# Reworked start of layer 0: merged gain and frequency load, halved first weight block, low parts of the first weight blocks on the vector engine, earlier rotary angles

A Trainium2 kernel in raw Bass, reviewed for correctness before it was run.

## The reference

~~~python
import jax, jax.numpy as jnp
from jax import lax
import numpy as np
D_MODEL = 1024
BATCH = 1
SEQ = 512
DEPTH = 2
N_MEM = 256
EPS = 1e-6
D_MIX = D_MODEL
MLA_HEADS = 8
MLA_NOPE = 64
MLA_ROPE = 32
MLA_V = 64
Q_LORA = 256
KV_LORA = 128
ROPE_THETA = 10000.0
Q_BLOCK = 128
MLA_WIDTH = MLA_HEADS * MLA_V
SG_HEADS = 8
SG_WIDTH = D_MIX - MLA_WIDTH
SG_HEAD_DIM = SG_WIDTH // SG_HEADS
CHUNK = 128
MEM_HEADS = 4
MEM_HEAD_DIM = D_MODEL // MEM_HEADS
D_FF = 2816
CONV_W = 3
IN_COLS = Q_LORA + KV_LORA + MLA_ROPE + 2 * SG_WIDTH
kernel_name = "hybrid_mla_gmlp_memory_convffn_encoder"
def rmsnorm(x, g):
    xf = x.astype(jnp.float32)
    y = xf * lax.rsqrt(jnp.mean(xf * xf, axis=-1, keepdims=True) + EPS)
    return (y * g.astype(jnp.float32)).astype(x.dtype)
def layernorm(x, g, b):
    xf = x.astype(jnp.float32)
    mu = jnp.mean(xf, axis=-1, keepdims=True)
    xc = xf - mu
    var = jnp.mean(xc * xc, axis=-1, keepdims=True)
    y = xc * lax.rsqrt(var + EPS) * g.astype(jnp.float32) + b.astype(jnp.float32)
    return y.astype(x.dtype)
def rope_tables(positions):
    half = MLA_ROPE // 2
    inv_freq = ROPE_THETA ** (-jnp.arange(half, dtype=jnp.float32) / half)
    ang = positions.astype(jnp.float32)[..., None] * inv_freq
    return jnp.cos(ang), jnp.sin(ang)
def apply_rope(x, cos, sin):
    x1, x2 = jnp.split(x, 2, axis=-1)
    c = cos.astype(x.dtype)
    s = sin.astype(x.dtype)
    return jnp.concatenate([x1 * c - x2 * s, x2 * c + x1 * s], axis=-1)
def mla_mixer(h_q, h_kv, k_pe, cos, sin, q_norm_g, w_uq, kv_norm_g, w_ukv):
    B, S, _ = h_q.shape
    q = (rmsnorm(h_q, q_norm_g) @ w_uq).reshape(B, S, MLA_HEADS, MLA_NOPE + MLA_ROPE)
    q_nope = q[..., :MLA_NOPE]
    q_pe = apply_rope(q[..., MLA_NOPE:], cos[:, :, None, :], sin[:, :, None, :])
    kv = (rmsnorm(h_kv, kv_norm_g) @ w_ukv).reshape(B, S, MLA_HEADS, MLA_NOPE + MLA_V)
    k_nope = kv[..., :MLA_NOPE]
    v = kv[..., MLA_NOPE:]
    k_pe = apply_rope(k_pe, cos, sin)
    scale = (MLA_NOPE + MLA_ROPE) ** -0.5
    nb = S // Q_BLOCK
    qn_blk = q_nope.reshape(B, nb, Q_BLOCK, MLA_HEADS, MLA_NOPE).transpose(1, 0, 2, 3, 4)
    qp_blk = q_pe.reshape(B, nb, Q_BLOCK, MLA_HEADS, MLA_ROPE).transpose(1, 0, 2, 3, 4)
    def attend(blk):
        qn, qp = blk
        s = (jnp.einsum('bqhd,bkhd->bhqk', qn, k_nope)
             + jnp.einsum('bqhr,bkr->bhqk', qp, k_pe))
        p = jax.nn.softmax(s.astype(jnp.float32) * scale, axis=-1).astype(v.dtype)
        return jnp.einsum('bhqk,bkhd->bqhd', p, v)
    o = lax.map(attend, (qn_blk, qp_blk))
    return o.transpose(1, 0, 2, 3, 4).reshape(B, S, MLA_WIDTH)
def spatial_gating_mixer(h_sg, ln_g, ln_b, w_s, b_s):
    B, S, _ = h_sg.shape
    z = jax.nn.gelu(h_sg)
    u, v = z[..., :SG_WIDTH], z[..., SG_WIDTH:]
    v = layernorm(v, ln_g, ln_b)
    nc = S // CHUNK
    v = v.reshape(B, nc, CHUNK, SG_HEADS, SG_HEAD_DIM)
    mixed = (jnp.einsum('hij,bcjhd->bcihd', w_s, v)
             + b_s.T[None, None, :, :, None])
    return u * mixed.reshape(B, S, SG_WIDTH)
def memory_attention(h, mem_h, w_mq, w_mkv, w_mo):
    B, S, _ = h.shape
    q = (h @ w_mq).reshape(B, S, MEM_HEADS, MEM_HEAD_DIM)
    kv = (mem_h @ w_mkv).reshape(B, -1, 2, MEM_HEADS, MEM_HEAD_DIM)
    k, v = kv[:, :, 0], kv[:, :, 1]
    s = jnp.einsum('bqhd,bmhd->bhqm', q, k).astype(jnp.float32) * (MEM_HEAD_DIM ** -0.5)
    p = jax.nn.softmax(s, axis=-1).astype(v.dtype)
    o = jnp.einsum('bhqm,bmhd->bqhd', p, v).reshape(B, S, D_MODEL)
    return o @ w_mo
def conv_ffn(h, w_up, conv_w, conv_b, w_down):
    S = h.shape[1]
    a = h @ w_up
    pad = CONV_W // 2
    ap = jnp.pad(a, ((0, 0), (pad, pad), (0, 0)))
    a = sum(ap[:, k:k + S] * conv_w[k] for k in range(CONV_W)) + conv_b
    g, up = jnp.split(a, 2, axis=-1)
    return (jax.nn.silu(g) * up) @ w_down
def setup_inputs(seed: int = 0) -> dict:
    key = jax.random.key(seed)
    ks = jax.random.split(key, 32)
    def nrm(k, shape, scale):
        return jax.random.normal(k, shape, jnp.float32) * scale
    def gain(k, shape):
        return 1.0 + 0.02 * jax.random.normal(k, shape, jnp.float32)
    L = DEPTH
    x = nrm(ks[0], (BATCH, SEQ, D_MODEL), 1.0)
    mem = nrm(ks[1], (BATCH, N_MEM, D_MODEL), 1.0)
    positions = (jnp.arange(SEQ, dtype=jnp.int32)[None, :]
                 + jax.random.randint(ks[2], (BATCH, 1), 0, 4096, dtype=jnp.int32))
    return {
        "x": x,
        "mem": mem,
        "positions": positions,
        "norm_mix_g": gain(ks[3], (L, D_MODEL)),
        "w_in": nrm(ks[4], (L, D_MODEL, IN_COLS), D_MODEL ** -0.5),
        "q_norm_g": gain(ks[5], (L, Q_LORA)),
        "w_uq": nrm(ks[6], (L, Q_LORA, MLA_HEADS * (MLA_NOPE + MLA_ROPE)), Q_LORA ** -0.5),
        "kv_norm_g": gain(ks[7], (L, KV_LORA)),
        "w_ukv": nrm(ks[8], (L, KV_LORA, MLA_HEADS * (MLA_NOPE + MLA_V)), KV_LORA ** -0.5),
        "sg_ln_g": gain(ks[9], (L, SG_WIDTH)),
        "sg_ln_b": nrm(ks[10], (L, SG_WIDTH), 0.02),
        "sg_w_s": nrm(ks[11], (L, SG_HEADS, CHUNK, CHUNK), 0.5 * CHUNK ** -0.5),
        "sg_b_s": gain(ks[12], (L, SG_HEADS, CHUNK)),
        "out_norm_mla_g": gain(ks[13], (L, MLA_WIDTH)),
        "out_norm_sg_g": gain(ks[14], (L, SG_WIDTH)),
        "w_out": nrm(ks[15], (L, D_MIX, D_MODEL), D_MIX ** -0.5),
        "norm_mem_g": gain(ks[16], (L, D_MODEL)),
        "mem_norm_g": gain(ks[17], (L, D_MODEL)),
        "w_mq": nrm(ks[18], (L, D_MODEL, D_MODEL), D_MODEL ** -0.5),
        "w_mkv": nrm(ks[19], (L, D_MODEL, 2 * D_MODEL), D_MODEL ** -0.5),
        "w_mo": nrm(ks[20], (L, D_MODEL, D_MODEL), D_MODEL ** -0.5),
        "norm_ffn_g": gain(ks[21], (L, D_MODEL)),
        "w_up": nrm(ks[22], (L, D_MODEL, 2 * D_FF), D_MODEL ** -0.5),
        "conv_w": nrm(ks[23], (L, CONV_W, 2 * D_FF), CONV_W ** -0.5),
        "conv_b": nrm(ks[24], (L, 2 * D_FF), 0.02),
        "w_down": nrm(ks[25], (L, D_FF, D_MODEL), D_FF ** -0.5),
        "final_norm_g": gain(ks[26], (D_MODEL,)),
    }
def reference(x, mem, positions, norm_mix_g, w_in, q_norm_g, w_uq, kv_norm_g, w_ukv,
              sg_ln_g, sg_ln_b, sg_w_s, sg_b_s, out_norm_mla_g, out_norm_sg_g, w_out,
              norm_mem_g, mem_norm_g, w_mq, w_mkv, w_mo, norm_ffn_g, w_up, conv_w,
              conv_b, w_down, final_norm_g):
    cos, sin = rope_tables(positions)
    c1 = Q_LORA
    c2 = c1 + KV_LORA
    c3 = c2 + MLA_ROPE
    for l in range(DEPTH):
        h = rmsnorm(x, norm_mix_g[l])
        proj = h @ w_in[l]
        h_q, h_kv, k_pe, h_sg = proj[..., :c1], proj[..., c1:c2], proj[..., c2:c3], proj[..., c3:]
        o_mla = mla_mixer(h_q, h_kv, k_pe, cos, sin, q_norm_g[l], w_uq[l], kv_norm_g[l], w_ukv[l])
        o_sg = spatial_gating_mixer(h_sg, sg_ln_g[l], sg_ln_b[l], sg_w_s[l], sg_b_s[l])
        o = jnp.concatenate([rmsnorm(o_mla, out_norm_mla_g[l]),
                             rmsnorm(o_sg, out_norm_sg_g[l])], axis=-1)
        x = x + o @ w_out[l]
        h = rmsnorm(x, norm_mem_g[l])
        m = rmsnorm(mem, mem_norm_g[l])
        x = x + memory_attention(h, m, w_mq[l], w_mkv[l], w_mo[l])
        h = rmsnorm(x, norm_ffn_g[l])
        x = x + conv_ffn(h, w_up[l], conv_w[l], conv_b[l], w_down[l])
    return rmsnorm(x, final_norm_g)
_drawn_inputs = setup_inputs
def setup_inputs(seed=0):
    import zlib
    import numpy as np
    out = dict(_drawn_inputs(seed))
    spreads = {}
    factors = {'q_norm_g': 5.062,
     'sg_ln_g': 8.0,
     'sg_ln_b': 8.0,
     'sg_b_s': 4.974,
     'out_norm_mla_g': 3.748,
     'out_norm_sg_g': 3.893,
     'norm_mem_g': 8.0,
     'mem_norm_g': 8.0,
     'norm_ffn_g': 3.752,
     'conv_b': 3.656,
     'final_norm_g': 2.814}
    for name, (base, spread) in spreads.items():
        noise = np.random.default_rng([zlib.crc32(name.encode()), seed]).standard_normal(out[name].shape)
        drawn = base * np.exp(spread * noise) if base else spread * noise
        out[name] = __import__('jax').numpy.asarray(drawn.astype(out[name].dtype))
    for name, factor in factors.items():
        out[name] = (out[name] * factor).astype(out[name].dtype)
    return out
~~~

## The kernel before

This version passed the check below.

Parts that the change does not touch are left out, as marked.

~~~python
import numpy as np
from contextlib import ExitStack
import concourse.bass as bass
from concourse import mybir
F32 = mybir.dt.float32
F32R = mybir.dt.float32r
I32 = mybir.dt.int32
ALU = mybir.AluOpType
ACT = mybir.ActivationFunctionType
AXX = mybir.AxisListType.X
P = 128
DEPTH, SEQ, D, N_MEM = 2, 512, 1024, 256
KD = D // P
TT = SEQ // P
EPS = 1e-6
HEADS, NOPE, ROPE, VD = 8, 64, 32, 64
QK = NOPE + ROPE
Q_LORA, KV_LORA = 256, 128
SG, SG_HEADS, SG_HD = 512, 8, 64
MEM_HEADS, MEM_HD = 4, 256
MT = N_MEM // P
D_FF = 2816
FT = D_FF // P
SCALE = float(QK) ** -0.5
MEM_SCALE = float(MEM_HD) ** -0.5
BLK = 1024
RAW, SPLIT = 4, 4
AHEAD = 3
B_LAT = 0
B_U = B_LAT + 4
B_WV = B_U + 4
B_V = B_WV + 2
B_HEAD = (B_WV + 1, B_V + 4, B_V + 5, B_V + 7)
B_WS = B_V + 6
B_OUT = B_V + 8
B_MK = B_OUT + 8
B_MV = B_MK + 8
B_MQ = B_MV + 8
B_MO = B_MQ + 8
B_UP = (B_MO + 8, B_MO + 8 + 24 + 12)
B_DN = (B_UP[0] + 24, B_UP[1] + 20)
GROUPS = (6, 5)
EARLY = 2
WARM = 16
BLOCKS = B_DN[1] + 10
assert BLOCKS % SPLIT == 0 and BLOCKS % RAW == 0
MIX, NQ, NKV, MLA, MTOK, MEM, FFN = range(7)
NORM_TILES = (8, 2, 1, 4, 8, 8, 8)
NORM_DIM = (D, Q_LORA, KV_LORA, HEADS * VD, D, D, D)
NORM_COLS = (SEQ, SEQ, SEQ, SEQ, N_MEM, SEQ, SEQ)
N_NORMS = len(NORM_TILES)
WIDE = {m: i for i, m in enumerate((MIX, NKV, NQ, MLA, MTOK, FFN))}
TOK = {m: i for i, m in enumerate((MIX, MEM))}
TILE0 = tuple(sum(NORM_TILES[:m]) for m in range(N_NORMS + 1))
ADD0 = tuple(sum(n - 1 for n in NORM_TILES[:m]) for m in range(N_NORMS + 1))
Y_TILES = tuple(0 if m in (MIX, NQ, MEM, FFN) else n for m, n in enumerate(NORM_TILES))
Y0 = tuple(sum(Y_TILES[:m]) for m in range(N_NORMS + 1))
G_MIX, G_Q, G_KV, G_MLA, G_SG, G_MTOK, G_MEM, G_FFN = 0, 8, 10, 11, 15, 19, 27, 35
C_BS = 43
C_W0, C_W1, C_W2, C_B = 51, 95, 139, 183
NPAR = 227
GAIN = (G_MIX, G_Q, G_KV, G_MLA, G_MTOK, G_MEM, G_FFN)
TWO_PI = 2 * np.pi
PI_A = 6.28125
PI_B = float(np.float32(np.round((TWO_PI - PI_A) * 2 ** 20) / 2 ** 20))
PI_C = float(np.float32(TWO_PI - PI_A - PI_B))
ROUND = 1.5 * 2.0 ** 23
PI_IN = 3.1415925
STAT_STEPS = ((0, 1), (0, 2), (0, 3), (1, 0))
ROOT_STEP = (1, 1)
NORM_STEPS = ((1, 2), (2, 0), (2, 2), (3, 0))
SPLIT_STEPS = ((1, 3), (2, 1), (2, 3), (3, 1))
MIX_STEPS = ((3, 2), (3, 3), (4, 2), (4, 3))
GATED_STEPS = ((5, 0), (5, 1), (5, 2), (5, 3))
GATED_ROOT = (6, 0)
SCALED_STEPS = {(6, 1): (0,), (6, 2): (1, 2), (6, 3): (3,)}
SQUARE_STEPS = ((4, 3), (5, 3), (7, 2))
ADD_STEPS = ((6, 1), (7, 3))
class Signal:
    def __init__(self, ctx, nc, name, per_layer, start=0):
        self.sem = ctx.enter_context(nc.semaphore(name))
        self.per_layer, self.start = per_layer, start
    def at(self, layer, n, later=0):
        return layer * self.per_layer + (n + self.start + later * self.per_layer)
def encoder_program(nc, blocks_d, xT_d, memT_d, pos_d, par_d, ln_d, fin_d, freq_d, out_d):
    with ExitStack() as ctx:
        def sb(name, shape, dt=F32):
            return ctx.enter_context(nc.sbuf_tensor(name, shape, dt))
        def sig(name, per_layer, start=0):
            return Signal(ctx, nc, name, per_layer, start)
        x = sb("x", [P, KD, SEQ])
        h_hi = sb("h_hi", [P, KD, SEQ], F32R)
        h_lo = sb("h_lo", [P, KD, SEQ], F32R)
        raw = sb("raw", [P, RAW, BLK])
        w_hi = sb("w_hi", [P, SPLIT, BLK], F32R)
        w_lo = sb("w_lo", [P, SPLIT, BLK], F32R)
        arena = sb("arena", [P, 32, SEQ], F32R)
        work = sb("work", [P, 19, SEQ])
        turn_q = sb("turn_q", [P, 2, SEQ])
        par = sb("par", [P, NPAR])
        mix_g = sb("mix_g", [P, (DEPTH + 1) * KD])
        freq = sb("freq", [P, 4])
        ones = sb("ones", [P, P])
        ident = sb("ident", [P, P])
        pairs = sb("pairs", [P, P])
        small = sb("small", [P, 96])
        q_hi, q_lo, k_hi, k_lo = (arena[:, 2 * i:2 * i + 2, :] for i in range(4))
        v_hi, v_lo = arena[:, 8:12, :], arena[:, 12:16, :]
        pt_hi = (arena[:, 16:20, :], h_hi[:, 0:4, :])
        pt_lo = (arena[:, 20:24, :], h_lo[:, 0:4, :])
        sv_hi, sv_lo = h_hi[:, 4:8, :], h_lo[:, 4:8, :]
# ... lines 112 to 145 left out
        ps = [ctx.enter_context(nc.psum_tensor(f"ps{i}", [P, SEQ], F32)) for i in range(8)]
        BM = (0, 1, 2, 3)
        BA, BB = (0, 1, 2, 3), (4, 5, 6, 7)
        BS, BT, BO = (6, 7, 5), (4, 2), (5, 6, 7, 4)
        B_PV = 3
        raw_in = [sig(f"raw_in{i}", 16 * BLOCKS // RAW) for i in range(RAW)]
        hi_done = sig("hi_done", BLOCKS)
        lo_done = sig("lo_done", BLOCKS)
        used = sig("used", BLOCKS, SPLIT)
        x_in = [ctx.enter_context(nc.semaphore(f"x_in{i}")) for i in range(KD // 2)]
        const_in = ctx.enter_context(nc.semaphore("const_in"))
        gain_in = [ctx.enter_context(nc.semaphore(f"gain_in{i}")) for i in range(2)]
        const_done = ctx.enter_context(nc.semaphore("const_done"))
        trig_dve = ctx.enter_context(nc.semaphore("trig_dve"))
        trig_act = ctx.enter_context(nc.semaphore("trig_act"))
        out_done = ctx.enter_context(nc.semaphore("out_done"))
        stored = ctx.enter_context(nc.semaphore("stored"))
        par_in = sig("par_in", 16)
        ln_in = sig("ln_in", 16)
        mem_in = sig("mem_in", 16)
        x_ready = sig("x_ready", 32, 8)
# ... lines 167 to 243 left out
        dve_passed = ctx.enter_context(nc.semaphore("dve_passed"))
        pe_passed = ctx.enter_context(nc.semaphore("pe_passed"))
        N_STEP = 73
        dve_step = sig("dve_step", N_STEP)
        def q_bank(h):
            return (4, 6)[h] if h < 2 else 4
        def k_bank(h):
            return (5, 7)[h] if h < 2 else 4
        def sum_bank(h):
            return 2 if h < HEADS - 1 else 1
        block = ctx.enter_context(nc.Block())
        @block.sync
        def _(sp):
            sp.dma_start(mix_g[:, 0:KD], par_d[0, :, G_MIX:G_MIX + KD]).then_inc(gain_in[0], 16)
            for n in range(RAW):
                sp.dma_start(x[:, 2 * n:2 * n + 2, :], xT_d[:, 2 * n:2 * n + 2, :]).then_inc(x_in[n], 16)
                sp.dma_start(raw[:, n, :], blocks_d[n]).then_inc(raw_in[n].sem, 16)
            with sp.Fori(0, DEPTH * BLOCKS // RAW - 1) as i:
                for r in range(RAW):
                    sp.wait_ge(lo_done.sem, i * RAW + (r + 1))
                    sp.dma_start(raw[:, r, :],
                                 blocks_d[bass.ds(i * RAW + (r + RAW), 1), :, :].rearrange("a p n -> (a p) n"))\
                        .then_inc(raw_in[r].sem, 16)
            for t in range(KD):
                sp.wait_ge(out_done, t + 1)
                sp.dma_start(out_d[:, t, :], conv[:, t, :]).then_inc(stored, 16)
            sp.wait_ge(stored, 16 * KD)
        @block.gpsimd
        def _(gp):
            gp.memset(ones[:, :], 1.0).then_inc(const_done, 1)
            gp.memset(ident[:, :], 0.0).then_inc(const_done, 1)
            gp.wait_ge(const_done, 2)
            gp.affine_select(out=ident[:, :], in_=ident[:, :], compare_op=ALU.not_equal, fill=1.0, base=0,
                             pattern=[[-1, P]], channel_multiplier=1).then_inc(const_done, 1)
            gp.memset(pairs[:, :], 0.0).then_inc(const_done, 1)
            gp.memset(turn_q[0:64, 0, :], 1.0).then_inc(const_done, 1)
            gp.wait_ge(const_done, 5)
            for r in (64, 96):
                for c in (64, 96):
                    gp.tensor_copy(pairs[r:r + 32, c:c + 32], ident[r:r + 32, r:r + 32]).then_inc(const_done, 1)
            def layer(l):
                def need(s, n):
                    gp.wait_ge(s.sem, s.at(l, n))
                def low(b, i=0, step=0):
                    gp.wait_ge(hi_done.sem, l * BLOCKS + i * step + (b + 1))
                    gp.tensor_tensor(w_lo[:, b % SPLIT, :], raw[:, b % RAW, :], w_hi[:, b % SPLIT, :].bitcast(F32),
                                     ALU.subtract).then_inc(lo_done.sem, 1)
                def lows(b0, n):
                    with gp.Fori(0, n // SPLIT) as i:
                        for r in range(SPLIT):
                            low(b0 + r, i, SPLIT)
                    for r in range(n // SPLIT * SPLIT, n):
                        low(b0 + r)
                def query_low(h):
                    need(qh_done, h + 1)
                    gp.tensor_tensor(q_lo[:, h % 2, :], qf[:, h % 2, :], q_hi[:, h % 2, :].bitcast(F32),
                                     ALU.subtract).then_inc(ql_done.sem, 1)
                def gate_low(t):
                    need(svh_done, t + 1)
                    gp.tensor_tensor(sv_lo[:, t, :], vt[:, t, :], sv_hi[:, t, :].bitcast(F32), ALU.subtract)\
                        .then_inc(svl_done.sem, 1)
                lows(0, B_V + AHEAD)
                for h in range(2):
                    query_low(h)
                for b in range(B_V + AHEAD, B_V + 7):
                    low(b)
                for h in range(HEADS):
                    if h % 2 == 1 and h != 3:
                        low(B_V + 7 + h // 2)
                    if h + 2 < HEADS:
                        query_low(h + 2)
# ... lines 315 to 324 left out
                for i in range(MEM_HEADS * TT):
                    mprobs(i)
                lows(B_MO + AHEAD, BLOCKS - (B_MO + AHEAD))
            for l in range(DEPTH):
                layer(l)
        @block.scalar
        def _(act):
            act.sem_inc(used.sem, SPLIT)
            act.dma_start(work[64:128, 2, :].bitcast(I32), pos_d.to_broadcast([2 * ROPE, SEQ])).then_inc(const_in, 16)
            act.dma_start(freq[:, :], freq_d).then_inc(const_in, 16)
            for n in range(1, DEPTH):
                act.dma_start(mix_g[:, KD * n:KD * n + KD], par_d[n, :, G_MIX:G_MIX + KD]).then_inc(gain_in[1], 16)
            act.dma_start(mix_g[:, KD * DEPTH:KD * DEPTH + KD], fin_d).then_inc(gain_in[1], 16)
            def hi(l, m, t, x_tiles, later=0):
                act.wait_ge(x_ready.sem, x_ready.at(l, x_tiles))
                g = mix_g[:, bass.ds(l * KD + (later * KD + t), 1)] if m == MIX \
                    else par[:, GAIN[m] + t:GAIN[m] + t + 1]
                act.activation(h_hi[:, t, :], x[:, t, :], ACT.Copy, scale=g).then_inc(nhi_done.sem, 1)
            def square(l, m, t, later=0):
                if t == 1 and m > 0:
                    act.wait_ge(nlo_done.sem, nlo_done.at(l, TILE0[m]))
                if t >= 3:
                    act.wait_ge(add_done.sem, add_done.at(l, ADD0[m] + t - 2, later))
                act.activation(acc if t == 0 else sq[:, (t - 1) % 2, :], x[:, t, :], ACT.Square)\
                    .then_inc(sq_done.sem, 1)
            def hi_and_square(l, m, t, x_tiles, later=0):
                hi(l, m, t, x_tiles, later)
                square(l, m, t, later)
            act.wait_ge(gain_in[0], 16)
            def layer(l):
                def need(s, n):
                    act.wait_ge(s.sem, s.at(l, n))
                def split(b, i=0, step=0):
                    r = b % RAW
                    act.wait_ge(raw_in[r].sem,
                                l * (16 * BLOCKS // RAW) + i * (16 * step // RAW) + 16 * (b // RAW + 1))
                    act.wait_ge(used.sem,
                                l * BLOCKS + i * step + (b + 1))
                    act.activation(w_hi[:, b % SPLIT, :], raw[:, r, :], ACT.Copy).then_inc(hi_done.sem, 1)
                def ahead(b, i=0, step=0):
                    if b + AHEAD < BLOCKS:
                        split(b + AHEAD, i, step)
                def block_used(b):
                    need(used, b + 1)
                def squares(m, src, ready, acc_t=acc):
                    n = NORM_COLS[m]
                    for t in range(NORM_TILES[m]):
                        ready(t)
                        if t == 1 and m > 0:
# ... lines 374 to 378 left out
                def root(m, v=nv, r=r0):
# ... lines 380 to 382 left out
                    need(ln_done, WIDE[m] + 1)
                    act.activation(r[:, 0:n], r[:, 0:n], ACT.Exp, scale=-0.5).then_inc(r0_done.sem, 1)
                def his(m, dst, blocks={}):
                    n = NORM_COLS[m]
                    for t in range(NORM_TILES[m]):
# ... lines 388 to 390 left out
                        act.activation(dst(t), sq[:, t % 2, 0:n], ACT.Copy,
                                       scale=par[:, GAIN[m] + t:GAIN[m] + t + 1]).then_inc(nhi_done.sem, 1)
                def small_root(i):
                    need(s_v, i + 1)
                    act.activation(sm_r, sm_v, ACT.Ln).then_inc(s_ln.sem, 1)
                    need(s_ln, i + 1)
                    act.activation(sm_r, sm_r, ACT.Exp, scale=-0.5).then_inc(s_r0.sem, 1)
                act.dma_start(par[:, :], par_d[bass.ds(l, 1), :, :].rearrange("a p n -> (a p) n"))\
                    .then_inc(par_in.sem, 16)
                if l == 0:
                    for t in range(KD):
                        hi(0, MIX, t, t + 1 - 8)
                        if t % 2 == 0 and t < 2 * RAW:
                            split(t // 2)
                        if t == 1:
                            square(0, MIX, 0)
                        if t >= 1:
                            square(0, MIX, t)
                    act.wait_ge(gain_in[1], 16 * DEPTH)
                else:
                    for b in range(AHEAD):
                        split(b)
                    for t in range(EARLY, KD):
                        hi_and_square(l, MIX, t, t + 1 - 8)
                for b in range(B_LAT + (l == 0), B_LAT + 4):
                    ahead(b)
                    if l == 0 and b == B_LAT + 2:
                        act.wait_ge(trig_dve, 1)
                        act.activation(turn_q[64:128, 0, :], work[64:128, 0, :], ACT.Sin).then_inc(trig_act, 1)
                act.preload_act_table_set("natural_log_exp_and_others")
                root(MIX)
                small_root(0)
                need(par_in, 16)
                block_used(B_LAT + 3)
                for j in range(2):
                    act.activation(cq_hi[:, j, :], ps[4 + j][:, :], ACT.Copy, scale=par[:, G_Q + j:G_Q + j + 1])\
                        .then_inc(nhi_done.sem, 1)
                    act.activation((acc, sq[:, 0, :])[j], ps[4 + j][:, :], ACT.Square).then_inc(sq_done.sem, 1)
                squares(NKV, lambda t: lat_kv, lambda t: need(lat_done, 1), acc_t=sq[:, 1, :])
                ahead(B_U)
                need(kpe_ready, 1)
                for p in range(2):
                    act.activation(k_hi[64:128, p, :], ps[7][64:128, :], ACT.Copy).then_inc(kpe_hi.sem, 1)
                ahead(B_U + 1)
                root(NKV, nv_kv)
# ... lines 436 to 439 left out
                act.dma_start(ln_gb.rearrange("p a n -> p (a n)"),
                              ln_d[bass.ds(l, 1), :].to_broadcast([P, 2 * SG])).then_inc(ln_in.sem, 16)
                ahead(B_U + 3)
                ahead(B_WV)
                for t in range(TT):
                    if t < TT - 1:
                        need(wv_mm, t + 1)
                    else:
                        block_used(B_WV)
                    act.activation(v_hi[:, t, :], ps[BB[t]][:, :], ACT.Copy).then_inc(vh_done.sem, 1)
                for t in range(TT):
                    act.activation(u[:, t, :], ps[BA[t]][:, :], ACT.Gelu_apprx_tanh, scale=rs_tok[:, t:t + 1])\
                        .then_inc(u_done.sem, 1)
                ahead(B_HEAD[0])
                def q_part(h):
                    need(qf_done, h + 1)
                    act.activation(q_hi[:, h % 2, :], qf[:, h % 2, :], ACT.Copy).then_inc(qh_done.sem, 1)
                def k_part(h):
                    if h % 2 == 0:
                        need(kp_mm, h // 2 + 1)
                    else:
                        block_used(B_HEAD[h // 2])
                    act.activation(k_hi[0:64, h % 2, :], ps[k_bank(h)][0:64, :], ACT.Copy).then_inc(kh_done.sem, 1)
                def exps(i):
                    need(nmax_done, i + 1)
                    if i >= 4:
                        need(turned, i - 3)
                    act.activation(e[i % 4], ps[BS[i % 3]][:, :], ACT.Exp, bias=low_score[:, i % 4:i % 4 + 1],
                                   scale=-1.0, accum_out=hsum[:, i % 8:i % 8 + 1]).then_inc(exp_done.sem, 1)
                def turned_hi(i):
                    need(turned, i + 1)
# ... lines 471 to 476 left out
                def copy_sums(h):
                    need(spread, h + 1)
                    if h > 0:
                        need(o_done, h)
                    act.activation(rsum, ps[sum_bank(h)][0:64, :], ACT.Copy).then_inc(rsum_done.sem, 1)
                def square_output(t):
                    need(o_done, 2 * t + 2)
# ... lines 484 to 634 left out
                def up_group(half, r, i, step):
# ... lines 636 to 641 left out
                    for j in range(2):
                        for s in range(2):
# ... lines 644 to 647 left out
                            act.activation(conv[:, bank + 2 * j + s, :], lin[:, 2 * j + s, :], ACT.Identity,
                                           bias=cb, scale=cw).then_inc(tap1.sem, 1)
                    for j in range(2):
                        act.wait_ge(taps.sem, l * (4 * FT) + i * (8 * step) + (8 * g + 4 * j + 2 + taps.start))
                        cg = conv[:, bank + 2 * j, :]
                        act.activation(cg, cg, ACT.Silu).then_inc(silu_done.sem, 1)
                    for j in range(2):
                        act.wait_ge(prod_done.sem, l * FT + i * (2 * step) + (2 * g + j + 1))
                        dst = hid_hi[:, bass.ds(i * (2 * step) + (2 * r + j), 1), :] if step \
                            else hid_hi[:, 2 * r + j:2 * r + j + 1, :]
                        act.activation(dst, conv[:, bank + 2 * j:bank + 2 * j + 1, :], ACT.Copy).then_inc(fh_done.sem, 1)
                for half in range(2):
                    peeled = 0
# ... lines 661 to 676 left out
            for t in range(KD):
                act.wait_ge(x_ready.sem, x_ready.at(DEPTH, t + 1 - 8))
                if t == 4:
                    act.preload_act_table_set("natural_log_exp_and_others")
                square(DEPTH, MIX, t)
            act.wait_ge(nv_done.sem, nv_done.at(DEPTH, 1))
            act.activation(r0, nv, ACT.Ln).then_inc(ln_done.sem, 1)
            act.wait_ge(ln_done.sem, ln_done.at(DEPTH, 1))
            act.activation(r0, r0, ACT.Exp, scale=-0.5).then_inc(r0_done.sem, 1)
        @block.vector
        def _(dve):
            pos_i = work[64:128, 2, :].bitcast(I32)
            pos, ang, kt, red = work[64:128, 3, :], work[64:128, 4, :], work[64:128, 5, :], work[64:128, 0, :]
            steps = [0]
            def prep(ins):
                steps[0] += 1
                ins.then_inc(const_done, 1)
                dve.wait_ge(const_done, 9 + steps[0])
            def first_tiles(n):
                dve.wait_ge(x_in[n], 16)
                dve.sem_inc(x_ready.sem, 2)
            dve.wait_ge(const_done, 9)
            dve.wait_ge(gain_in[0], 16)
            dve.sem_inc(scaled.sem, scaled.start)
            def angles():
                dve.wait_ge(const_in, 32)
                prep(dve.tensor_copy(pos, pos_i))
                prep(dve.tensor_scalar(ang, pos, freq[64:128, 0:1], None, ALU.mult))
                prep(dve.tensor_scalar(kt, ang, float(1 / TWO_PI), freq[64:128, 2:3], ALU.mult, ALU.add))
                prep(dve.tensor_scalar(kt, kt, ROUND, None, ALU.add))
                prep(dve.tensor_scalar(kt, kt, ROUND, None, ALU.subtract))
                prep(dve.scalar_tensor_tensor(out=red, in0=kt, scalar=-PI_A, in1=ang, op0=ALU.mult, op1=ALU.add))
                prep(dve.scalar_tensor_tensor(out=red, in0=kt, scalar=-PI_B, in1=red, op0=ALU.mult, op1=ALU.add))
                prep(dve.scalar_tensor_tensor(out=red, in0=kt, scalar=-PI_C, in1=red, op0=ALU.mult, op1=ALU.add))
                prep(dve.tensor_scalar(red, red, freq[64:128, 3:4], None, ALU.add))
                prep(dve.tensor_scalar(red, red, -PI_IN, PI_IN, ALU.max, ALU.min))
                dve.sem_inc(trig_dve, 1)
            def signed_sine():
                dve.wait_ge(trig_act, 1)
                prep(dve.tensor_scalar(turn_q[64:128, 0, :], turn_q[64:128, 0, :], freq[64:128, 1:2], None, ALU.mult))
            def low_and_add(l, m, t, later=0):
                dve.wait_ge(nhi_done.sem, nhi_done.at(l, TILE0[m] + t + 1, later))
                g = mix_g[:, bass.ds(l * KD + (later * KD + t), 1)] if m == MIX \
                    else par[:, GAIN[m] + t:GAIN[m] + t + 1]
                dve.scalar_tensor_tensor(out=h_lo[:, t, :], in0=x[:, t, :], scalar=g, in1=h_hi[:, t, :].bitcast(F32),
                                         op0=ALU.mult, op1=ALU.subtract).then_inc(nlo_done.sem, 1)
                if t >= 1:
                    dve.wait_ge(sq_done.sem, sq_done.at(l, TILE0[m] + t + 1, later))
                    if t >= 2:
                        dve.wait_ge(add_done.sem, add_done.at(l, ADD0[m] + t - 1, later))
                    dve.tensor_tensor(acc, acc, sq[:, (t - 1) % 2, :], ALU.add).then_inc(add_done.sem, 1)
            def adds(l, m, first=1, end=None):
                n = NORM_COLS[m]
                for t in range(first, end or NORM_TILES[m]):
                    dve.wait_ge(sq_done.sem, sq_done.at(l, TILE0[m] + t + 1))
                    if t >= 2:
                        dve.wait_ge(add_done.sem, add_done.at(l, ADD0[m] + t - 1))
                    dve.tensor_tensor(acc[:, 0:n], acc[:, 0:n], sq[:, (t - 1) % 2, 0:n], ALU.add)\
                        .then_inc(add_done.sem, 1)
            def layer_tools(l):
                count = [0]
# ... lines 738 to 748 left out
                def newton(m, nv=nv):
# ... lines 750 to 754 left out
                    link(dve.scalar_tensor_tensor(out=a, in0=a, scalar=1.5, in1=r, op0=ALU.add, op1=ALU.mult))
                def apply(m, src, hi, lo):
                    n = NORM_COLS[m]
                    def y(t):
# ... lines 759 to 762 left out
                    for t in range(NORM_TILES[m]):
# ... lines 764 to 766 left out
                        dve.scalar_tensor_tensor(out=lo(t), in0=sq[:, t % 2, 0:n],
                                                 scalar=par[:, GAIN[m] + t:GAIN[m] + t + 1], in1=hi(t).bitcast(F32),
                                                 op0=ALU.mult, op1=ALU.subtract).then_inc(nlo_done.sem, 1)
                def small_root(i, out=sm_t):
                    need(s_r0, i + 1)
                    link(dve.tensor_tensor(sm_t, sm_r, sm_r, ALU.mult))
                    link(dve.scalar_tensor_tensor(out=sm_t, in0=sm_t, scalar=-0.5, in1=sm_v, op0=ALU.mult, op1=ALU.mult))
                    link(dve.scalar_tensor_tensor(out=out, in0=sm_t, scalar=1.5, in1=sm_r, op0=ALU.add, op1=ALU.mult))
                return need, link, mean_square, newton, apply, small_root, count
            def layer(l):
                need, link, mean_square, newton, apply, small_root, count = layer_tools(l)
                def token_sums(m):
                    need(ssq_tok, TOK[m] + 1)
                if l == 0:
                    first_tiles(0)
                    for t in range(KD):
                        low_and_add(l, MIX, t)
                        if t < KD // 2 - 1:
                            first_tiles(t + 1)
                    angles()
                    dve.wait_ge(gain_in[1], 16 * DEPTH)
                else:
                    for t in range(EARLY, KD):
                        low_and_add(l, MIX, t)
                mean_square(MIX, 0)
                token_sums(MIX)
                dve.tensor_scalar(sm_v, ps[1][:, 0:TT], 1.0 / D, EPS, ALU.mult, ALU.add).then_inc(s_v.sem, 1)
                newton(MIX)
                small_root(0, rs_tok)
                need(used, B_LAT + 4)
                dve.tensor_tensor(lat_kv, ps[6][:, :], rs, ALU.mult).then_inc(lat_done.sem, 1)
                dve.tensor_tensor(key, ps[7][64:128, :], rs[64:128, :], ALU.mult).then_inc(lat_done.sem, 1)
                for j in range(2):
                    need(nhi_done, TILE0[NQ] + j + 1)
                    need(sq_done, TILE0[NQ] + j + 1)
                    dve.scalar_tensor_tensor(out=cq_lo[:, j, :], in0=ps[4 + j][:, :], scalar=par[:, G_Q + j:G_Q + j + 1],
                                             in1=cq_hi[:, j, :].bitcast(F32), op0=ALU.mult, op1=ALU.subtract)\
                        .then_inc(nlo_done.sem, 1)
                adds(l, NQ)
                need(lat_done, 2)
                dve.sem_inc(dve_passed, 1)
                if l == 0:
                    signed_sine()
                dve.tensor_tensor(key, key, turn_q[64:128, 0, :], ALU.mult).then_inc(key_turned.sem, 1)
                link(dve.tensor_scalar(nv, nv, EPS / SCALE ** 2, None, ALU.mult))
                mean_square(NKV, 5, nv_kv)
# ... lines 813 to 837 left out
                def k_part(h):
                    need(kh_done, h + 1)
                    dve.tensor_tensor(k_lo[0:64, h % 2, :], ps[k_bank(h)][0:64, :], k_hi[0:64, h % 2, :].bitcast(F32),
                                      ALU.subtract).then_inc(kl_done.sem, 1)
                def maximum(i, mm, done, scores, minus_scale):
                    c = slice(i % 4, i % 4 + 1)
# ... lines 844 to 1026 left out
                def up_group(half, r, i, step):
# ... lines 1028 to 1050 left out
                    def low(j):
                        dve.wait_ge(fh_done.sem, l * FT + i * (2 * step) + (2 * g + j + 1))
                        at = bass.ds(i * (2 * step) + (2 * r + j), 1) if step else slice(2 * r + j, 2 * r + j + 1)
                        dve.tensor_tensor(hid_lo[:, at, :], conv[:, bank + 2 * j:bank + 2 * j + 1, :],
                                          hid_hi[:, at, :].bitcast(F32), ALU.subtract).then_inc(fl_done.sem, 1)
                    dve.wait_ge(used.sem, l * BLOCKS + i * (4 * step) + (B_UP[half] + 4 * r + 4 + SPLIT))
                    if g:
                        dve.wait_ge(taps.sem, l * (4 * FT) + i * (8 * step) + 8 * g)
# ... lines 1059 to 1089 left out
            for j in range(4):
                t = 4 + j
                if j < 3:
                    dve.wait_ge(down_mm.sem, down_mm.at(DEPTH - 1, j + 1))
                else:
                    dve.wait_ge(used.sem, used.at(DEPTH - 1, BLOCKS))
                dve.tensor_tensor(x[:, t, :], x[:, t, :], ps[BA[j]][:, :], ALU.add).then_inc(x_ready.sem, 1)
                if j > 0:
                    adds(DEPTH, MIX, t - 1, t)
# ... lines 1099 to 1104 left out
        @block.tensor
        def _(pe):
            pe.wait_ge(const_done, 3)
            for _ in range(WARM):
                pe.matmul(ps[0][:, 0:P], ones[:, :], ones[:, :], start=True, stop=True)
            def layer(l):
                def need(s, n):
                    pe.wait_ge(s.sem, s.at(l, n))
                def block_ready(b, i=0, step=0):
                    pe.wait_ge(lo_done.sem, l * BLOCKS + i * step + (b + 1))
                def product3(out, a_hi, a_lo, b_hi, b_lo, first, last):
                    pe.matmul(out, a_hi, b_hi, start=first, stop=False)
                    pe.matmul(out, a_hi, b_lo, start=False, stop=False)
                    return pe.matmul(out, a_lo, b_hi, start=False, stop=last)
                def sum_squares(m, bank, acc_t=acc):
                    n = NORM_COLS[m]
                    if NORM_TILES[m] > 1:
                        need(add_done, ADD0[m + 1])
                    else:
# ... lines 1124 to 1135 left out
                def turns(n, final):
                    return [(jk, j) for j in range(n) for jk in range(2)] if final \
                        else [(jk, j) for jk in range(2) for j in range(n)]
                def project(b0, banks, x_hi, x_lo, ready, n=SEQ, cols=None, blocks=4, i=0, step=0,
                            between=None, norm_after=None, order=None, tile_mm=None,
                            bank_free=lambda j: None):
                    order = order or list(range(blocks))
                    for n_kp, kp in enumerate(order):
# ... lines 1144 to 1148 left out
                        for jk, j in turns(len(banks), final):
# ... lines 1150 to 1158 left out
                            if tile_mm and final and jk == 1 and j < len(banks) - 1:
                                last.then_inc(tile_mm.sem, 1)
                        last.then_inc(used.sem, 1)
                def project_tokens(b0, banks, x_hi, x_lo, ready, between=None, at=2, tile_mm=None):
                    for kp in range(4):
# ... lines 1164 to 1167 left out
                        for jk, j in turns(len(banks), kp == 3):
# ... lines 1169 to 1174 left out
                            if tile_mm and k == 7 and j < len(banks) - 1:
                                last.then_inc(tile_mm.sem, 1)
                        last.then_inc(used.sem, 1)
                def normed(m):
                    return lambda k: need(nlo_done, TILE0[m] + k + 1)
                def latent_sums():
                    need(lat_done, 2)
                    need(nlo_done, TILE0[NQ] + 2)
                    sum_squares(NKV, 5, acc_t=sq[:, 1, :])
                    sum_squares(NQ, 4)
                    need(key_turned, 1)
                    pe.matmul(ps[7][:, :], pairs[64:128, :], key, start=True, stop=True).then_inc(kpe_ready.sem, 1)
                def mixers_norm():
                    need(x_ready, 0)
                    sum_squares(MIX, 0)
                    token_sums(MIX, 1)
                project(B_LAT, BB, h_hi, h_lo, normed(MIX),
                        cols=[slice(0, 128), slice(128, 256), slice(256, 384), slice(320, 448)],
                        between=mixers_norm)
                need(s_v, 1)
                project_tokens(B_U, BA, h_hi, h_lo, lambda k: None, between=latent_sums, at=1)
                block_ready(B_WV)
                wh, wl = halves(B_WV, 512)
                need(nlo_done, TILE0[NKV] + 1)
                for t in range(TT):
                    c = slice(P * t, P * t + P)
                    last = product3(ps[BB[t]][:, :], ckv_hi[:, 0, c], ckv_lo[:, 0, c], wh[:, 0, :], wl[:, 0, :],
                                    True, True)
                    if t < TT - 1:
                        last.then_inc(wv_mm.sem, 1)
                last.then_inc(used.sem, 1)
                def q_proj(h):
                    b = B_HEAD[h // 2]
# ... lines 1208 to 1219 left out
                def k_proj(h):
# ... lines 1221 to 1227 left out
                    product3(ps[k_bank(h)][0:NOPE, :], wh[:, 0, c], wl[:, 0, c], ckv_hi[:, 0, :], ckv_lo[:, 0, :],
                             True, True).then_inc((used if h % 2 else kp_mm).sem, 1)
                def scores(i):
                    h, t = divmod(i, TT)
# ... lines 1232 to 1461 left out
def _weight_blocks(w_in, w_uq, w_ukv, w_s, w_out, w_mkv, w_mq, w_mo, w_up, w_down):
# ... lines 1463 to 1500 left out
    return out
def _columns(v):
    return v.reshape(-1, P).T
def kernel(**inputs):
# ... lines 1505 to 1518 left out
    freq[64:, 0] = np.tile(inv, 4)
    freq[64:, 1] = 1.0
    freq[96:112, 1] = -1.0
    freq[64:96, 2], freq[64:96, 3] = 0.25, np.pi / 2
    arrays = {
        "blocks": blocks,
        "xT": np.ascontiguousarray(a["x"][0].T.reshape(KD, P, SEQ).transpose(1, 0, 2)),
        "memT": np.ascontiguousarray(a["mem"][0].T.reshape(KD, P, N_MEM).transpose(1, 0, 2)),
        "pos": np.ascontiguousarray(a["positions"]),
        "par": np.ascontiguousarray(par),
        "ln": np.ascontiguousarray(np.concatenate([a["sg_ln_g"], a["sg_ln_b"]], 1)),
        "fin": np.ascontiguousarray(_columns(a["final_norm_g"])),
        "freq": freq,
    }
    nc = bacc.Bacc("TRN2", target_bir_lowering=False, num_devices=1)
    args = [nc.dram_tensor(f"{n}_d", v.shape, mybir.dt.from_np(v.dtype), kind="ExternalInput").ap()
            for n, v in arrays.items()]
    out = nc.dram_tensor("outT_d", (P, KD, SEQ), F32, kind="ExternalOutput").ap()
    encoder_program(nc, *args, out)
    r = run_bass_kernel_spmd(nc, [{f"{n}_d": v for n, v in arrays.items()}], core_ids=[0])
    outT = r.results[0]["outT_d"]
    return np.ascontiguousarray(outT.transpose(1, 0, 2).reshape(D, SEQ).T)[None]
~~~

## The change

The change shortens the time before the first useful matmul. One small DMA brings all mix gains, the final gain and the rotary constants. The first x tile and the first half of weight block 0 come separately, so the tensor engine can start on k tile 0 early. In layer 0 the vector engine computes the low parts of weight blocks 0 to 3 and does the angle arithmetic between its norm steps. The scalar engine takes the sine inside its first loop and defers two weight splits until after the root of the norm.

~~~diff
--- before.py
+++ after.py
@@ -81,9 +81,9 @@
         self.sem = ctx.enter_context(nc.semaphore(name))
         self.per_layer, self.start = per_layer, start
     def at(self, layer, n, later=0):
         return layer * self.per_layer + (n + self.start + later * self.per_layer)
-def encoder_program(nc, blocks_d, xT_d, memT_d, pos_d, par_d, ln_d, fin_d, freq_d, out_d):
+def encoder_program(nc, blocks_d, xT_d, memT_d, pos_d, par_d, ln_d, gains_d, out_d):
     with ExitStack() as ctx:
         def sb(name, shape, dt=F32):
             return ctx.enter_context(nc.sbuf_tensor(name, shape, dt))
         def sig(name, per_layer, start=0):
@@ -97,10 +97,10 @@
         arena = sb("arena", [P, 32, SEQ], F32R)
         work = sb("work", [P, 19, SEQ])
         turn_q = sb("turn_q", [P, 2, SEQ])
         par = sb("par", [P, NPAR])
-        mix_g = sb("mix_g", [P, (DEPTH + 1) * KD])
-        freq = sb("freq", [P, 4])
+        mix_g = sb("mix_g", [P, (DEPTH + 1) * KD + 4])
+        freq = mix_g[:, (DEPTH + 1) * KD:]
         ones = sb("ones", [P, P])
         ident = sb("ident", [P, P])
         pairs = sb("pairs", [P, P])
         small = sb("small", [P, 96])
@@ -151,11 +151,15 @@
         raw_in = [sig(f"raw_in{i}", 16 * BLOCKS // RAW) for i in range(RAW)]
         hi_done = sig("hi_done", BLOCKS)
         lo_done = sig("lo_done", BLOCKS)
         used = sig("used", BLOCKS, SPLIT)
+        half_in = ctx.enter_context(nc.semaphore("half_in"))
+        half_hi = ctx.enter_context(nc.semaphore("half_hi"))
+        half_lo = ctx.enter_context(nc.semaphore("half_lo"))
+        x_first = ctx.enter_context(nc.semaphore("x_first"))
         x_in = [ctx.enter_context(nc.semaphore(f"x_in{i}")) for i in range(KD // 2)]
         const_in = ctx.enter_context(nc.semaphore("const_in"))
-        gain_in = [ctx.enter_context(nc.semaphore(f"gain_in{i}")) for i in range(2)]
+        gain_in = ctx.enter_context(nc.semaphore("gain_in"))
         const_done = ctx.enter_context(nc.semaphore("const_done"))
         trig_dve = ctx.enter_context(nc.semaphore("trig_dve"))
         trig_act = ctx.enter_context(nc.semaphore("trig_act"))
         out_done = ctx.enter_context(nc.semaphore("out_done"))
@@ -253,10 +257,14 @@
             return 2 if h < HEADS - 1 else 1
         block = ctx.enter_context(nc.Block())
         @block.sync
         def _(sp):
-            sp.dma_start(mix_g[:, 0:KD], par_d[0, :, G_MIX:G_MIX + KD]).then_inc(gain_in[0], 16)
-            for n in range(RAW):
+            sp.dma_start(mix_g[:, :], gains_d).then_inc(gain_in, 16)
+            sp.dma_start(x[:, 0, :], xT_d[:, 0, :]).then_inc(x_first, 16)
+            sp.dma_start(raw[:, 0, 0:512], blocks_d[0, :, 0:512]).then_inc(half_in, 16)
+            sp.dma_start(x[:, 1, :], xT_d[:, 1, :]).then_inc(x_in[0], 16)
+            sp.dma_start(raw[:, 0, 512:BLK], blocks_d[0, :, 512:BLK]).then_inc(raw_in[0].sem, 16)
+            for n in range(1, RAW):
                 sp.dma_start(x[:, 2 * n:2 * n + 2, :], xT_d[:, 2 * n:2 * n + 2, :]).then_inc(x_in[n], 16)
                 sp.dma_start(raw[:, n, :], blocks_d[n]).then_inc(raw_in[n].sem, 16)
             with sp.Fori(0, DEPTH * BLOCKS // RAW - 1) as i:
                 for r in range(RAW):
@@ -301,9 +309,13 @@
                 def gate_low(t):
                     need(svh_done, t + 1)
                     gp.tensor_tensor(sv_lo[:, t, :], vt[:, t, :], sv_hi[:, t, :].bitcast(F32), ALU.subtract)\
                         .then_inc(svl_done.sem, 1)
-                lows(0, B_V + AHEAD)
+                if l == 0:
+                    gp.wait_ge(lo_done.sem, SPLIT)
+                    lows(SPLIT, B_V + AHEAD - SPLIT)
+                else:
+                    lows(0, B_V + AHEAD)
                 for h in range(2):
                     query_low(h)
                 for b in range(B_V + AHEAD, B_V + 7):
                     low(b)
@@ -330,12 +342,8 @@
         @block.scalar
         def _(act):
             act.sem_inc(used.sem, SPLIT)
             act.dma_start(work[64:128, 2, :].bitcast(I32), pos_d.to_broadcast([2 * ROPE, SEQ])).then_inc(const_in, 16)
-            act.dma_start(freq[:, :], freq_d).then_inc(const_in, 16)
-            for n in range(1, DEPTH):
-                act.dma_start(mix_g[:, KD * n:KD * n + KD], par_d[n, :, G_MIX:G_MIX + KD]).then_inc(gain_in[1], 16)
-            act.dma_start(mix_g[:, KD * DEPTH:KD * DEPTH + KD], fin_d).then_inc(gain_in[1], 16)
             def hi(l, m, t, x_tiles, later=0):
                 act.wait_ge(x_ready.sem, x_ready.at(l, x_tiles))
                 g = mix_g[:, bass.ds(l * KD + (later * KD + t), 1)] if m == MIX \
                     else par[:, GAIN[m] + t:GAIN[m] + t + 1]
@@ -349,9 +357,12 @@
                     .then_inc(sq_done.sem, 1)
             def hi_and_square(l, m, t, x_tiles, later=0):
                 hi(l, m, t, x_tiles, later)
                 square(l, m, t, later)
-            act.wait_ge(gain_in[0], 16)
+            act.wait_ge(gain_in, 16)
+            def first_hi(t):
+                act.wait_ge(*((x_first, 16) if t == 0 else (x_in[t // 2], 16)))
+                act.activation(h_hi[:, t, :], x[:, t, :], ACT.Copy, scale=mix_g[:, t:t + 1]).then_inc(nhi_done.sem, 1)
             def layer(l):
                 def need(s, n):
                     act.wait_ge(s.sem, s.at(l, n))
                 def split(b, i=0, step=0):
@@ -360,8 +371,14 @@
                                 l * (16 * BLOCKS // RAW) + i * (16 * step // RAW) + 16 * (b // RAW + 1))
                     act.wait_ge(used.sem,
                                 l * BLOCKS + i * step + (b + 1))
                     act.activation(w_hi[:, b % SPLIT, :], raw[:, r, :], ACT.Copy).then_inc(hi_done.sem, 1)
+                def split_first():
+                    act.wait_ge(used.sem, 1)
+                    act.wait_ge(half_in, 16)
+                    act.activation(w_hi[:, 0, 0:512], raw[:, 0, 0:512], ACT.Copy).then_inc(half_hi, 1)
+                    act.wait_ge(raw_in[0].sem, 16)
+                    act.activation(w_hi[:, 0, 512:BLK], raw[:, 0, 512:BLK], ACT.Copy).then_inc(hi_done.sem, 1)
                 def ahead(b, i=0, step=0):
                     if b + AHEAD < BLOCKS:
                         split(b + AHEAD, i, step)
                 def block_used(b):
@@ -398,29 +415,38 @@
                 act.dma_start(par[:, :], par_d[bass.ds(l, 1), :, :].rearrange("a p n -> (a p) n"))\
                     .then_inc(par_in.sem, 16)
                 if l == 0:
                     for t in range(KD):
-                        hi(0, MIX, t, t + 1 - 8)
-                        if t % 2 == 0 and t < 2 * RAW:
+                        first_hi(t)
+                        if t == 0:
+                            split_first()
+                        elif t % 2 == 0:
                             split(t // 2)
+                        if t == 5:
+                            act.wait_ge(trig_dve, 1)
+                            act.activation(turn_q[64:128, 0, :], work[64:128, 0, :], ACT.Sin).then_inc(trig_act, 1)
                         if t == 1:
                             square(0, MIX, 0)
                         if t >= 1:
                             square(0, MIX, t)
-                    act.wait_ge(gain_in[1], 16 * DEPTH)
+                    act.sem_inc(x_ready.sem, x_ready.start)
                 else:
                     for b in range(AHEAD):
                         split(b)
                     for t in range(EARLY, KD):
                         hi_and_square(l, MIX, t, t + 1 - 8)
-                for b in range(B_LAT + (l == 0), B_LAT + 4):
-                    ahead(b)
-                    if l == 0 and b == B_LAT + 2:
-                        act.wait_ge(trig_dve, 1)
-                        act.activation(turn_q[64:128, 0, :], work[64:128, 0, :], ACT.Sin).then_inc(trig_act, 1)
+                if l == 0:
+                    need(add_done, ADD0[MIX] + KD - 1)
+                    ahead(B_LAT + 1)
+                else:
+                    for b in range(B_LAT, B_LAT + 4):
+                        ahead(b)
                 act.preload_act_table_set("natural_log_exp_and_others")
                 root(MIX)
                 small_root(0)
+                if l == 0:
+                    ahead(B_LAT + 2)
+                    ahead(B_LAT + 3)
                 need(par_in, 16)
                 block_used(B_LAT + 3)
                 for j in range(2):
                     act.activation(cq_hi[:, j, :], ps[4 + j][:, :], ACT.Copy, scale=par[:, G_Q + j:G_Q + j + 1])\
@@ -691,27 +717,37 @@
             def prep(ins):
                 steps[0] += 1
                 ins.then_inc(const_done, 1)
                 dve.wait_ge(const_done, 9 + steps[0])
-            def first_tiles(n):
-                dve.wait_ge(x_in[n], 16)
-                dve.sem_inc(x_ready.sem, 2)
             dve.wait_ge(const_done, 9)
-            dve.wait_ge(gain_in[0], 16)
+            dve.wait_ge(gain_in, 16)
             dve.sem_inc(scaled.sem, scaled.start)
-            def angles():
-                dve.wait_ge(const_in, 32)
+            def turns_of_angles():
+                dve.wait_ge(const_in, 16)
                 prep(dve.tensor_copy(pos, pos_i))
                 prep(dve.tensor_scalar(ang, pos, freq[64:128, 0:1], None, ALU.mult))
                 prep(dve.tensor_scalar(kt, ang, float(1 / TWO_PI), freq[64:128, 2:3], ALU.mult, ALU.add))
                 prep(dve.tensor_scalar(kt, kt, ROUND, None, ALU.add))
                 prep(dve.tensor_scalar(kt, kt, ROUND, None, ALU.subtract))
+            def angles_reduced():
                 prep(dve.scalar_tensor_tensor(out=red, in0=kt, scalar=-PI_A, in1=ang, op0=ALU.mult, op1=ALU.add))
                 prep(dve.scalar_tensor_tensor(out=red, in0=kt, scalar=-PI_B, in1=red, op0=ALU.mult, op1=ALU.add))
                 prep(dve.scalar_tensor_tensor(out=red, in0=kt, scalar=-PI_C, in1=red, op0=ALU.mult, op1=ALU.add))
+            def angles_bounded():
                 prep(dve.tensor_scalar(red, red, freq[64:128, 3:4], None, ALU.add))
                 prep(dve.tensor_scalar(red, red, -PI_IN, PI_IN, ALU.max, ALU.min))
                 dve.sem_inc(trig_dve, 1)
+            def first_low(b):
+                dve.wait_ge(hi_done.sem, b + 1)
+                dve.tensor_tensor(w_lo[:, b, :], raw[:, b, :], w_hi[:, b, :].bitcast(F32), ALU.subtract)\
+                    .then_inc(lo_done.sem, 1)
+            def first_low_halves():
+                dve.wait_ge(half_hi, 1)
+                dve.tensor_tensor(w_lo[:, 0, 0:512], raw[:, 0, 0:512], w_hi[:, 0, 0:512].bitcast(F32), ALU.subtract)\
+                    .then_inc(half_lo, 1)
+                dve.wait_ge(hi_done.sem, 1)
+                dve.tensor_tensor(w_lo[:, 0, 512:BLK], raw[:, 0, 512:BLK], w_hi[:, 0, 512:BLK].bitcast(F32),
+                                  ALU.subtract).then_inc(lo_done.sem, 1)
             def signed_sine():
                 dve.wait_ge(trig_act, 1)
                 prep(dve.tensor_scalar(turn_q[64:128, 0, :], turn_q[64:128, 0, :], freq[64:128, 1:2], None, ALU.mult))
             def low_and_add(l, m, t, later=0):
@@ -777,15 +813,19 @@
                 need, link, mean_square, newton, apply, small_root, count = layer_tools(l)
                 def token_sums(m):
                     need(ssq_tok, TOK[m] + 1)
                 if l == 0:
-                    first_tiles(0)
+                    turns_of_angles()
                     for t in range(KD):
                         low_and_add(l, MIX, t)
-                        if t < KD // 2 - 1:
-                            first_tiles(t + 1)
-                    angles()
-                    dve.wait_ge(gain_in[1], 16 * DEPTH)
+                        if t == 0:
+                            first_low_halves()
+                        elif t % 2 == 0:
+                            first_low(t // 2)
+                        if t == 1:
+                            angles_reduced()
+                        if t == 3:
+                            angles_bounded()
                 else:
                     for t in range(EARLY, KD):
                         low_and_add(l, MIX, t)
                 mean_square(MIX, 0)
@@ -1110,9 +1150,12 @@
             def layer(l):
                 def need(s, n):
                     pe.wait_ge(s.sem, s.at(l, n))
                 def block_ready(b, i=0, step=0):
-                    pe.wait_ge(lo_done.sem, l * BLOCKS + i * step + (b + 1))
+                    if l == 0 and b == 0:
+                        pe.wait_ge(half_lo, 1)
+                    else:
+                        pe.wait_ge(lo_done.sem, l * BLOCKS + i * step + (b + 1))
                 def product3(out, a_hi, a_lo, b_hi, b_lo, first, last):
                     pe.matmul(out, a_hi, b_hi, start=first, stop=False)
                     pe.matmul(out, a_hi, b_lo, start=False, stop=False)
                     return pe.matmul(out, a_lo, b_hi, start=False, stop=last)
@@ -1187,9 +1230,13 @@
                 def mixers_norm():
                     need(x_ready, 0)
                     sum_squares(MIX, 0)
                     token_sums(MIX, 1)
-                project(B_LAT, BB, h_hi, h_lo, normed(MIX),
+                def first_inputs(k):
+                    if l == 0 and k == 1:
+                        pe.wait_ge(lo_done.sem, 1)
+                    need(nlo_done, TILE0[MIX] + k + 1)
+                project(B_LAT, BB, h_hi, h_lo, first_inputs,
                         cols=[slice(0, 128), slice(128, 256), slice(256, 384), slice(320, 448)],
                         between=mixers_norm)
                 need(s_v, 1)
                 project_tokens(B_U, BA, h_hi, h_lo, lambda k: None, between=latent_sums, at=1)
@@ -1526,10 +1573,10 @@
         "memT": np.ascontiguousarray(a["mem"][0].T.reshape(KD, P, N_MEM).transpose(1, 0, 2)),
         "pos": np.ascontiguousarray(a["positions"]),
         "par": np.ascontiguousarray(par),
         "ln": np.ascontiguousarray(np.concatenate([a["sg_ln_g"], a["sg_ln_b"]], 1)),
-        "fin": np.ascontiguousarray(_columns(a["final_norm_g"])),
-        "freq": freq,
+        "gains": np.ascontiguousarray(np.concatenate(
+            [_columns(a["norm_mix_g"][l]) for l in range(DEPTH)] + [_columns(a["final_norm_g"]), freq], 1)),
     }
     nc = bacc.Bacc("TRN2", target_bir_lowering=False, num_devices=1)
     args = [nc.dram_tensor(f"{n}_d", v.shape, mybir.dt.from_np(v.dtype), kind="ExternalInput").ap()
             for n, v in arrays.items()]
~~~

## The check

The check is the build for the chip, then a run in the instruction-level simulator with its race detector on. The run must end, and the outputs must be finite and agree with the reference within bounds. The ways it can end:

A. it passes
B. a data race: two accesses to the same memory (SBUF, PSUM or DRAM) that nothing orders, a PSUM bank conflict among them
C. a semaphore race: a wait that different increments can meet, or an increment or clear that is not ordered with a wait and can change what the wait sees
D. deadlock or hang: instructions wait on each other for ever, whether the build finds the cycle, the simulator stops, or the run times out
E. NaN or inf turns up in an output or on the way
F. wrong values: finite, but they differ from the reference by more than the check allows
G. a read of memory that was never written or still holds another tile's data, or an access out of bounds
H. the build refuses the kernel: no space, an operand or instruction that the hardware rules do not allow, or a check of the builder such as low-precision accumulation
I. the chip stops the program with an error

## The review, before the run

**`lo_done`, now fed by two engines.** In layer 0 the vector engine raises it four times: `first_low_halves()` at t=0, then `first_low(t // 2)` at t=2, 4, 6. GpSimd first executes `gp.wait_ge(lo_done.sem, SPLIT)`, which only those four can meet, so its increments follow. `lows(4, 9)` gives two trips of four (blocks 4–11) plus block 12, the same end as `lows(0, 13)`.

**Split count.** `hi_done` rises for block 0 (second half), for 1–3 at t=2, 4, 6, then for 4, 5, 6 through `ahead(1)`, `ahead(2)`, `ahead(3)`. The order is unbroken. Block 4 needs `raw_in[0]` at 32: 16 from the second half and 16 from the SP loop. `half_in` is separate, so no wait is met by the wrong DMA.

**Block 0 in halves.** The tensor engine waits `half_lo` for k=0, then `lo_done` ≥ 1 in `first_inputs` at k=1. The latent columns end at 448, so each k tile fits its 512-column half. The first project block is not final, so `turns` puts jk outermost and k=1 matmuls follow that wait. `project` is partly hidden, but `ready(k)` must already precede the use of tile k.

**Reuse of `raw` slot 0.** SP overwrites it after `lo_done` ≥ 1, signalled by the second vector subtract. The first-half subtract is earlier on the same engine, and both scalar reads are covered by `half_hi` and `hi_done`. This relies on completion in order within the vector queue; the kernel relies on the same on the tensor engine with `used`. Later writes to `w_hi` and `w_lo` slot 0 are ordered through `used` ≥ 5.

**x tiles.** The vector engine no longer waits `x_in`, but `low_and_add` waits `nhi_done`, raised by `first_hi(t)` after `x_first` or `x_in[t // 2]`. t=1 uses `x_in[0]`, which now carries tile 1 only. `x_ready` gets its start value 8 from the scalar engine after the loop. The tensor engine's `need(x_ready, 0)` needs exactly 8. The vector increments come later, behind that wait.

**Deadlock.** The scalar engine waits `trig_dve` at t=5. The vector engine raises it after its t=3 step, which needs `nhi_done` 4 and `sq_done` 4. Square 3 needs only `add_done` 1, so both arrive. `need(add_done, 7)` needs eight squares, all issued by then. `split(4)` needs block 0 used. `root(MIX)` needs only latent-projection and norm sums, none of which uses blocks 5 or 6, so deferring them closes no cycle.

**Constants.** `gains` is 8+8+8+4 = 28 columns, equal to the new `mix_g`. `freq` is its last four. Argument order matches `encoder_program`. Both readers wait `gain_in` 16, and `const_in` drops to 16 because only positions remain. `prep` counts 5+3+2, then the signed sine, so its waits on `const_done` still line up.

**Angle scratch: least trust.** `work` tiles 0, 3, 4, 5 (partitions 64–127) are now written while squares run. The old code wrote them after the adds, so an alias with `sq` could have gone unreported there and would race now. The definitions of `sq` and `acc` are not shown. The old order excludes `acc` from those tiles, because the tensor engine still had to read it. Tile 2 is excluded for both because positions land there at the start. The low tiles are probably `conv` and separate from `sq`. That is likely, not proved.

**Numerics and space.** The vector subtract has the same operands and output type as the GpSimd one it replaces. Merging `freq` into `mix_g` leaves SBUF use essentially unchanged. Three more semaphores should fit. The sine between Copy and Square needs only a table load.

Chances: A 0.81, B 0.08, C 0.03, D 0.03, E 0.005, F 0.02, G 0.01, H 0.01, I 0.005.

Forecast: A.

## The result

The version passed the check. It also gave the right result on a Trainium2 chip.

## Why

No run with a part left out is shown. The explanation therefore rests on the code and on one passing run with the race detector on.

**`lo_done` with two producers.** In layer 0 the vector engine raises it four times: `first_low_halves()` at t=0 and `first_low(t // 2)` at t=2, 4 and 6. GpSimd's weight work there starts with `gp.wait_ge(lo_done.sem, SPLIT)`, and only those four increments can meet that wait. `lows(SPLIT, B_V + AHEAD - SPLIT)` is `lows(4, 9)`, which covers blocks 4 to 12 and ends where `lows(0, 13)` ended. Keeping `lows(0, B_V + AHEAD)` in layer 0 would have written blocks 0 to 3 twice and counted them twice (not run).

**Block 0 in halves.** The first half has its own chain of `half_in`, `half_hi` and `half_lo`. The second half keeps `raw_in[0]`, `hi_done` and `lo_done`, so those counts stay at one block each. `split(4)` still waits for `raw_in[0]` at 32: 16 from the second half and 16 from the refill. Had both halves raised `raw_in[0]`, they alone would have made 32, and block 4 could have been split from old bytes (not run).

On the tensor engine, `block_ready` waits for `half_lo`, and `first_inputs` waits for `lo_done` at 1 when k is 1. On the vector engine `first_low_halves()` stands before the low part of tile 1. `nlo_done` at 2 therefore also comes after it, and the explicit wait spares the code from leaning on that queue order.

**x tiles.** Tile 0 raises `x_first`; tile 1 alone raises `x_in[0]`. `first_hi` waits for the matching one, and the vector engine reads x only after `nhi_done`. Waiting for `x_in[0]` at t=0 would have made the work on tile 0 wait for tile 1 too. `x_ready` still starts at 8, now through `act.sem_inc(x_ready.sem, x_ready.start)` after every x wait.

**The sine.** In scalar code order, `square(0, MIX, 3)` at t=3 stands before `act.wait_ge(trig_dve, 1)` at t=5. In vector code order, `low_and_add` for t=3, which waits for `sq_done` at 4, stands before `angles_bounded()`, which raises `trig_dve`. So the fourth square is issued before the scalar engine waits. With the sine at t=3, the scalar wait would precede the square that the vector engine needs before raising `trig_dve`, and neither would move (not run).

`dve.sem_inc(trig_dve, 1)` is a bare increment. It is safe because each `prep` ends with `dve.wait_ge(const_done, 9 + steps[0])`, so the last clamp has completed.

**Constants.** `mix_g` has 24 + 4 columns, and `gains` has 8 + 8 + 8 + 4. Only the positions DMA now raises `const_in`, so the wait fell from 32 to 16; left at 32 it would never be met (not run).

**Angle scratch.** `work` tiles 0, 3, 4 and 5 are now written while squares are being formed. Where `sq` and `acc` lie is in lines left out. The pass with the race detector on speaks against a clash; the printed code alone does not prove it. Whether the new start is faster is not shown.

## On a chip

This version also gave the right result on a Trainium2 chip, so what the simulator left open did not show there; that is one result, and it does not cover every timing of DMAs and engines. A bare increment such as `act.sem_inc(x_ready.sem, x_ready.start)` does not wait for earlier engine work to complete (the Trainium skill, "PSUM — Partial Sum Buffer"), but by the code it only needs to vouch for x having landed, and the waits in `first_hi` stand before it.

## The review in hindsight

The forecast of a pass was right. The deciding steps were the counts. "GpSimd first executes `gp.wait_ge(lo_done.sem, SPLIT)`, which only those four can meet" closed the shared semaphore. "`half_in` is separate, so no wait is met by the wrong DMA" closed the halved load. The deadlock paragraph followed the sine wait back to square 3 and `add_done` 1, which is the chain that decides it.

The place given the least trust, the angle scratch in `work`, was well chosen, since its aliases are in lines left out. The review used the old order to exclude tile 2 and `acc`, and said that `sq` was "likely, not proved". The pass agrees with that.

One order that it did not spell out is that each `prep` waits for its own completion, which makes the bare `dve.sem_inc(trig_dve, 1)` a sound signal to the sine.

## What to carry to other kernels

When a load or a piece of work is cut in two, give the extra part its own semaphore, so that the old counts still advance once per block, check that every user of the whole block is ordered after both parts, and recompute every wait whose number of producers changed. When work moves to a second engine that raises the same semaphore, make the first engine wait for the exact count before it adds its own. When work is moved forward into a loop that two engines share, write out both code orders and check that what one engine needs stands before the other's wait, and look again at scratch memory that used to be written later.
